# A change to a kernel

A Trainium2 kernel in raw Bass. Each change is traced through the code before it is run; then its result is given, and at the end why.

## The inputs

From the reference program:

~~~python
D_MODEL = 1024
BATCH = 1
SEQ = 512
DEPTH = 2
GRID_W = 64
CTX_LEN = 256
HEAD_DIM = 64
N_HEADS_A = 8
N_KV_A = 2
N_HEADS_B = 8
N_KV_B = 2
BRANCH_WIDTH = 512
CONV_K = 3
WINDOW = 128
Q_BLOCK = 128
N_BRANCH = 3
N_EXPERTS = 16
EXPERT_HIDDEN = 1024
CAPACITY_FACTOR = 2
ROPE_BASE = 10000.0
EPS = 1e-6
NEG_INF = -1e30
KV_A = N_KV_A * HEAD_DIM
KV_B = N_KV_B * HEAD_DIM
KV_END = 2 * KV_A + 2 * KV_B
OFF_QA = KV_END
OFF_QB = OFF_QA + N_HEADS_A * HEAD_DIM
OFF_CONV = OFF_QB + N_HEADS_B * HEAD_DIM
OFF_GATE = OFF_CONV + 3 * BRANCH_WIDTH
PROJ_WIDTH = OFF_GATE + N_BRANCH * D_MODEL
DEPTH_2 = 1
A_HEAD_DIM = 64
A_HEADS_PER_GROUP = 4
A_GROUPS = ((128, 1), (512, 4), (2048, 16))
A_HEADS = A_HEADS_PER_GROUP * len(A_GROUPS)
A_WIDTH = A_HEADS * A_HEAD_DIM
A_OUT = A_HEADS_PER_GROUP * A_HEAD_DIM
A_ROT_DIM = A_HEAD_DIM // 4
A_ROPE_THETA = 500000.0
B_HEADS = 8
B_NOPE = 64
B_ROPE = 32
B_QK = B_NOPE + B_ROPE
B_V = 64
B_Q_RANK = 512
B_KV_RANK = 256
B_ROPE_THETA = 10000.0
def setup_inputs(seed=0):
    out = dict(first_inputs(seed))
    for name, value in second_inputs(seed + 1).items():
        if name != "x":
            out[name + "_2"] = value
    return out
def setup_inputs(seed=0):
    import zlib
    import numpy as np
    out = dict(_drawn_inputs(seed))
    spreads = {}
    factors = {'g_mix': 3.532,
     'g_ffn': 4.627,
     'qg_a': 8.0,
     'kg_a': 8.0,
     'qg_b': 8.0,
     'kg_b': 8.0,
     'sink_b': 8.0,
     'b_gate_2': 64.0,
     'mla_q_norm_2': 22.68,
     'norm_mix_pre_2': 6.072,
     'mla_kv_norm_2': 8.0,
     'w_o_a_2': 3.127,
     'norm_mix_post_2': 8.0,
     'norm_mlp_pre_2': 8.0,
     'norm_mlp_post_2': 21.702}
    for name, (base, spread) in spreads.items():
        noise = np.random.default_rng([zlib.crc32(name.encode()), seed]).standard_normal(out[name].shape)
        drawn = base * np.exp(spread * noise) if base else spread * noise
        out[name] = __import__('jax').numpy.asarray(drawn.astype(out[name].dtype))
    for name, factor in factors.items():
        out[name] = (out[name] * factor).astype(out[name].dtype)
    return out
~~~

## The kernel

This version passes the check below. Parts that the changes do not touch are left out, as marked.

~~~python
from contextlib import ExitStack
import numpy as np
import concourse.bass as bass
from concourse import mybir
F32 = mybir.dt.float32
BF16 = mybir.dt.bfloat16
F32R = mybir.dt.float32r
U32 = mybir.dt.uint32
ALU = mybir.AluOpType
ACT = mybir.ActivationFunctionType
AX = mybir.AxisListType.X
D = 1024
NX = 512
NC_ = 256
T0 = NX + NC_
KD = 8
NE = 16
# ... lines 18 to 58 left out
    at, off = {}, 0
    for n, a in parts.items():
        at[n] = (off, a.shape[1])
# ... lines 62 to 71 left out
    def up(self, stage, *name):
        self.n += 1
        assert self.settled or (stage, name) not in self.value
        self.value[stage, name] = self.n
        return self.sem, 1
    def at(self, stage, *name):
        return self.sem, self.value[stage, name] if self.settled else 1
class Banks:
    def __init__(self, tiles):
        self.tiles, self.of, self.held = tiles, {}, {}
# ... lines 82 to 84 left out
    def take(self, key, *freed):
        tile, when = self.queue.pop(0)
        self.queue.append((tile, freed))
        self.of[key] = tile
        return tile, when
    def hold(self, key, *freed):
        tile, when = self.queue.pop(0)
        self.held[key] = (tile, freed)
        self.of[key] = tile
# ... lines 94 to 97 left out
    def then_inc(self, sem, by):
        return self
    def wait_ge(self, sem, value):
        return self
    def matmul(self, *a, **k):
        return self
# ... lines 104 to 109 left out
    def wait_ge(self, sem, value):
        if self.counts.get(id(sem), 0) < value:
            self.counts[id(sem)] = value
            self.e.wait_ge(sem, value)
# ... lines 114 to 129 left out
        self.tensor_copy, self.tensor_reduce, self.reciprocal = e.tensor_copy, e.tensor_reduce, e.reciprocal
# ... lines 131 to 135 left out
        self.pieces, self.units, self.n, self.unit, self.plain, self.heads = [], [], 0, {}, {}, set()
    def split(self, name, cols, *pieces):
        first, size = self.n, 0
        for srcs, many in pieces:
# ... lines 140 to 142 left out
        self.unit[name] = len(self.units)
# ... lines 144 to 152 left out
        self.first = first or range(len(aps))
    def add(self, srcs, many, kind, what):
        s = self.first[self.n] if self.n < len(self.aps) else (self.n - len(self.aps)) % self.turn
        self.n += 1
        self.count[s] += 16 * len(srcs)
        return s, srcs, many, kind, what, (self.sems[s], self.count[s])
# ... lines 159 to 172 left out
def build(nc, I, cst, cmask, crope, at, out):
    ctx = ExitStack()
    with ctx:
        def sb(name, cols, dt=F32):
            return ctx.enter_context(nc.sbuf_tensor(name, [128, cols], dt))
        def sem(name):
            return ctx.enter_context(nc.semaphore(name))
# ... lines 180 to 185 left out
        tmp = sb("tmp", 5632)
# ... lines 187 to 195 left out
        eps = sb("eps", 1)
        wr = sb("wr", 256)
        sm = sb("sm", 64)
# ... lines 199 to 201 left out
        whole = ctx.enter_context(nc.psum_tensor("ps", [128, 4096], F32))
        bank = Banks([whole[:, 1024 * i:1024 * i + 1024] for i in range(4)])
# ... lines 204 to 206 left out
        s_c, s_m, s_x, s_r, s_out, s_rows, s_sk, s_cr = (
            sem(n) for n in ("s_c", "s_m", "s_x", "s_r", "s_out", "s_rows", "s_sk", "s_cr"))
# ... lines 209 to 222 left out
        p_pt, p_xt, p_mod, p_modt, dn, p_bo, p_n, a_hd, a_sc, a_tr, a_pv, p_br, p_rt, p_xs, e_in, e_tr, e_dn, e_cb, p_out = signals(
            "p_pt", "p_xt", "p_mod", "p_modt", "dn", "p_bo", "p_n", "a_hd", "a_sc", "a_tr", "a_pv", "p_br", "p_rt", "p_xs",
            "e_in", "e_tr", "e_dn", "e_cb", "p_out")
        c_st, c_mod, hi, c_xh, c_ev, c_sq, c_ln, c_ex, n_sq, n_ln, n_rs, a_ex, a_pt, a_rb, g_sg, r_act, c_xs, e_si, e_y, c_out = signals(
            "c_st", "c_mod", "hi", "c_xh", "c_ev", "c_sq", "c_ln", "c_ex", "n_sq", "n_ln", "n_rs", "a_ex", "a_pt", "a_rb", "g_sg",
            "r_act", "c_xs", "e_si", "e_y", "c_out")
        d_st, d_mod, d_md, lo, d_y, d_xl, d_sw, d_z, d_s, d_o, d_cv, a_rm, a_ng, a_su, a_rc, a_tl, a_ov, d_wg, d_xo, r_dve, e_hb, e_ht, e_st, d_lz, d_ff, d_an, d_out = signals(
            "d_st", "d_mod", "d_md", "lo", "d_y", "d_xl", "d_sw", "d_z", "d_s", "d_o", "d_cv", "a_rm", "a_ng", "a_su", "a_rc", "a_tl", "a_ov",
            "d_wg", "d_xo", "r_dve", "e_hb", "e_ht", "e_st", "d_lz", "d_ff", "d_an", "d_out")
        l_rc, l_na, l_ma, l_an = signals("l_rc", "l_na", "l_ma", "l_an")
# ... lines 233 to 250 left out
        def expert_memory(l):
            m = Mem()
            m.stack = ctx.enter_context(ExitStack())
            if l:
                m.hbuf = AR(10240, 2048)
                m.stack.enter_context(nc.sbuf_tensor("early1", [128, EARLY[1] * SLOT], F32))
                m.taken = m.stack.enter_context(nc.sbuf_tensor("taken1", [128, 4096], F32))[:, :].rearrange("p (b d) -> p b d", b=4)
                return m
            m.hbuf = m.stack.enter_context(nc.sbuf_tensor(f"hbuf{l}", [128, 1536], F32))
            m.GC = m.stack.enter_context(nc.sbuf_tensor("gc", [128, 2048], F32R))[:, :].rearrange("p (g t) -> p g t", g=8)
            m.yc = m.stack.enter_context(nc.sbuf_tensor("yc", [128, 2048], F32R))[:, :]
            m.stack.enter_context(nc.sbuf_tensor("apart", [128, 512], F32))
# ... lines 263 to 265 left out
        MD, ME, MO = [None] * 3, [None] * 2, [None] * 2
# ... lines 267 to 270 left out
        with nc.sbuf_tensor("ada", [128, 12288], F32) as ada:
# ... lines 272 to 321 left out
        GX = gx[:, :].rearrange("p (g t) -> p g t", g=8)
        YX = [[[y[:, 1024 * j:1024 * j + 1024] for j in (0, 1)] for y in ys] for ys in ((y0, y1), (y2, y3))]
        LISTS = [[AR(R2 + 768 * i, 768) for i in range(4)], [AR(10240 + 512 * i, 512) for i in range(4)]]
        affT = aff[:, 0:96].rearrange("p (t e) -> p t e", t=6)
        TAKE, PICK = aff[:, 96:112].bitcast(U32), aff[:, 112:144]
# ... lines 327 to 399 left out
        def expert_loads(l):
            found = []
            def add(name, src, *freed):
                srcs = [(lambda b: b, src.rearrange("(p k) n -> p (k n)", k=2)) if l else
                        (lambda b: b.rearrange("p (k n) -> p k n", k=2), src.rearrange("(k p) n -> p k n", p=128))]
                if l and len(found) == STRIPS:
                    srcs = [(lambda b: b, src.rearrange("(p k) (q n) -> p (k q) n", k=2, q=4))]
                found.append((name, ES[l].add(srcs, SLOT, "plain", freed)))
# ... lines 408 to 411 left out
            def down(p):
                for f2 in range(4):
                    for x in (0, 1):
                        add(("dn", p, f2, x), I["w_e_down"][l][2 * p + x][256 * f2:256 * f2 + 256, :], e_dn, f"e{l}", p, f2)
# ... lines 416 to 448 left out
        WX = [mixer_weights(0), mixer_weights(1), None]
        EL = [expert_loads(0), None]
        for i, of in enumerate(ES[1].sems):
# ... lines 452 to 454 left out
        WX[2] = second_weights()
# ... lines 456 to 459 left out
        def halves_of(X, u):
            first, last, cols, size = X.units[u]
# ... lines 462 to 464 left out
        def split_pieces(X, u):
            first, last = X.units[u][:2]
# ... lines 467 to 476 left out
        def act_high(e, X, u, only=None):
            if u >= len(X.units):
                return
            m = MD[int(X.key[1])]
            for q, (s, srcs, many, kind, what, arrived) in split_pieces(X, u)[slice(None) if only is None else slice(only, only + 1)]:
                e.wait_ge(*arrived)
                if q > 1:
                    e.wait_ge(*multiplied(X, q - 2))
                o = 1024 * (q % 2)
                e.activation(in_heads(X, u, m.WH[:, o:o + many]), heads_of(X, u, halves.aps[s], many), ACT.Copy).then_inc(*hi.up(X.key, q))
        def dve_low(e, X, u, only=None):
# ... lines 488 to 495 left out
        def sp_dense(e, X, before, between={}):
# ... lines 497 to 505 left out
        def pe_linear3(e, X, name, M, T, key, *freed, low=None):
            u = X.unit[name]
            m = MD[int(X.key[1])]
            wh, wl = halves_of(X, u)
# ... lines 510 to 520 left out
        def pe_values3(e, X, name, chunks, low, key, *freed, behind=None):
            u = X.unit[name]
            m = MD[int(X.key[1])]
            wh, wl = halves_of(X, u)
            bufs = []
# ... lines 526 to 530 left out
            first = X.units[u][0]
# ... lines 532 to 555 left out
        def pe_aside(e, X, name, what, M, kn, o, last, key, *freed):
            u = X.unit[name]
            m = MD[int(X.key[1])]
            wh, wl = halves_of(X, u)
# ... lines 560 to 615 left out
        def dve_gain(e, pair, many=2):
# ... lines 617 to 660 left out
        def dve_fold(e, pair):
# ... lines 662 to 667 left out
            e.tensor_tensor(o, ps, b.unsqueeze(3).broadcast_to([128, 4, 4, many]), ALU.add).then_inc(*d_mod.up("mod", pair, 1))
            if n2 != 1:
                dve_gain(e, pair, many)
        def act_square(e, stage, k, src, T, bufs, total=None, seen=lambda t: t):
            if total is None:
                if k > 1:
                    e.wait_ge(*p_n.at(stage, k - 2))
                dst = bufs[k % 2]
            elif k == 0:
                dst = total
            else:
                if k > 2:
                    e.wait_ge(*l_na.at(stage, k - 2))
                dst = bufs[(k - 1) % 2]
            e.activation(seen(dst[:, 0:T]), src, ACT.Square).then_inc(*n_sq.up(stage, k))
        def pool_square(e, stage, k, T, bufs, total):
# ... lines 684 to 694 stand in the diff
            def add(src, first=False, last=False):
# ... lines 696 to 708 stand in the diff
                e.wait_ge(*w)
        def pe_square(e, stage, k, kn, T, sq):
            ps = bank.of["norm", stage]
            e.wait_ge(*n_sq.at(stage, k))
            for a, b in segs(T):
                i = e.matmul(ps[:, a:b], ones[:, :], sq[:, a:b], start=k == 0, stop=k == kn - 1)
            i.then_inc(*p_n.up(stage, k))
        def pe_total(e, stage, kn, T, total, last):
            pe_norm_take(e, stage)
            ps = bank.of["norm", stage]
            e.wait_ge(*l_na.at(stage, kn - 2))
            for a, b in segs(T):
                e.matmul(ps[:, a:b], ones[:, :], total[:, a:b], start=True, stop=False)
            e.wait_ge(*n_sq.at(stage, kn - 1))
            for a, b in segs(T):
                i = e.matmul(ps[:, a:b], ones[:, :], last[:, a:b], start=False, stop=True)
            i.then_inc(*p_n.up(stage, kn - 1))
        def act_rstd(e, stage, kn, T, n):
            r = rst[:, 0:T]
            e.wait_ge(*p_n.at(stage, kn - 1))
            e.activation(r, bank.of["norm", stage][:, 0:T], ACT.Ln, bias=eps[:, 0:1], scale=1.0 / n).then_inc(*n_ln.up(stage))
            e.wait_ge(*n_ln.at(stage))
            e.activation(r, r, ACT.Exp, scale=-0.5).then_inc(*n_rs.up(stage))
# ... lines 732 to 746 left out
        SUMS = sm[:, 32:38]
        VALUE = lambda h: KD // len(PARTS) * h
        def act_start(e):
# ... lines 750 to 757 left out
            for c in range(6):
# ... lines 759 to 761 left out
                e.activation(tmp[:, 2304 * (c % 2):2304 * (c % 2) + 1024], xload[:, c, :], ACT.Square,
                             accum_out=SUMS[:, c:c + 1]).then_inc(*n_sq.up("n0", c))
# ... lines 764 to 788 left out
            e.tensor_copy(PT[:, 0:128], bank.of["bias"][:, 0:128]).then_inc(*d_st.up("st", "bias"))
# ... lines 790 to 808 left out
            e.tensor_scalar(less[:, :], sink[:, :], -1.0, None, ALU.mult).then_inc(*d_st.up("st", "less"))
            e.wait_ge(s_m, 16)
            e.tensor_copy(MB[:, :], AR(R2, NMASK)).then_inc(*d_st.up("st", "mask"))
# ... lines 812 to 856 left out
        def act_split_mod(e, l, k):
            m, X = MD[l], WX[l]
            for w, (a, b) in enumerate(segs(T0)):
                e.wait_ge(*d_y.at(X.key, k, w))
                e.activation(m.XH[:, k, a:b], raw2[k % 2][:, a:b], ACT.Identity,
                             bias=mcol(l, 0, k, w)).then_inc(*c_xh.up(X.key, "mod", k, w))
# ... lines 863 to 910 left out
        def dve_rope(e, stage, n, T, M, sin, dst, lo_, normed, swap=SWAP16):
# ... lines 912 to 1060 left out
                e.tensor_scalar(ng, mx, -s["scale"], None, ALU.mult).then_inc(*a_ng.up(A.stage, i))
# ... lines 1062 to 1064 left out
                e.scalar_tensor_tensor(out=f(ng), in0=f(mx), scalar=-s["scale"], in1=less, op0=ALU.mult, op1=ALU.min).then_inc(*a_ng.up(A.stage, i))
                e.wait_ge(*a_ng.at(A.stage, i))
                e.tensor_tensor(f(A.small(i, 3)), f(ng), sk, ALU.add).then_inc(*a_ng.up(A.stage, i, "sink"))
        def act_soft(e, A, i):
# ... lines 1069 to 1072 left out
            src, dst = A.units(i, A.scores(i)), A.units(i, A.P[i % 3])
            for u in range(s["U"]):
                e.activation(dst[:, u], src[:, u], ACT.Exp, bias=A.small(i, 1)[:, u:u + 1], scale=s["scale"],
                             accum_out=A.small(i, 2)[:, u:u + 1]).then_inc(*a_ex.up(A.stage, i, u))
# ... lines 1077 to 1095 left out
        def load_sides(A, i, n):
            blocks, dst, shape = A.steps[i][0]["loads"][n]
            ps = turned.of[A.stage, i, n][:, 0:128 * len(blocks)]
            return dst, (ps.rearrange("p (c q) -> p c q", q=128) if shape is None else ps.rearrange("p (g c q) -> p g c q", g=shape, q=128))
        def act_turn(e, A, i):
# ... lines 1101 to 1103 left out
            dst, src = load_sides(A, i, 0)
            e.wait_ge(*a_tr.at(A.stage, i, 0))
            e.activation(dst, src, ACT.Copy).then_inc(*a_pt.up(A.stage, i))
        def dve_turn(e, A, i):
# ... lines 1108 to 1110 left out
            for n in range(1, A.last_load(i) + 1):
                dst, src = load_sides(A, i, n)
# ... lines 1113 to 1116 left out
        def pe_product(e, A, g):
            pv = A.groups[g]["pv"]
            first = A.ends[g - 1] + 1 if g else 0
# ... lines 1120 to 1143 left out
        def pe_attention(e, A):
# ... lines 1145 to 1151 left out
            for i in range(n):
                last = A.last_load(i)
# ... lines 1154 to 1192 left out
        def mixer_attention(l):
# ... lines 1194 to 1196 left out
            for br in (0, 1):
                for c in range(4):
# ... lines 1199 to 1204 left out
                    for part in range(2):
                        PT = PTB[:, len(groups) % 2]
                        steps = []
                        for qb in (2 * part, 2 * part + 1):
# ... lines 1209 to 1226 left out
                            apart = (1, len(prods)) if third is not None else (None, None)
# ... lines 1228 to 1240 left out
                    if l == 0:
# ... lines 1242 to 1245 left out
                        both = tuple(t.unsqueeze(2).broadcast_to([128, 2, 2]) for t in sinks) if br else None
# ... lines 1247 to 1269 left out
        def pe_branch0(e, br, d, dd, freed):
            X = WX[0]
            u = X.unit["b", br, d]
            wh, wl = halves_of(X, u)
# ... lines 1274 to 1435 left out
        def pe_choice(e, l):
# ... lines 1437 to 1451 left out
            for k in range(KD):
                for a, b, cap, c0, c1 in sides:
                    e.matmul(lg[:, 16 * c0:16 * c1].rearrange("p (c e) -> p c e", e=16), modv[:, l, 24 + k, c0 // 4:c0 // 4 + 1].broadcast_to([128, 128]),
                             wrv[:, l, k].unsqueeze(1).broadcast_to([128, c1 - c0, 16]), start=k == 0 and c0 == 0, stop=False,
                             skip_group_check=True)
# ... lines 1457 to 1459 left out
            for n, of in enumerate((A1v[:, 1, 1, :, 0], modv[:, 1, 24:32, 0]) if l else ()):
                for j in (0, 1):
                    for h in (0, 1):
                        o = 520 + 8 * n + j
                        i = e.matmul(lg[64 * h:64 * h + 64, o:o + 7:2], ident[:, j:128:2], of[:, h:8:2], start=False, stop=True,
                                     skip_group_check=True)
# ... lines 1466 to 1475 left out
            for a, b, cap, c0, c1 in sides:
                r = 8 * c0
                for c in range(c0, c1):
                    i = e.matmul(ps[r:r + 16, 128 * (c - c0):128 * (c - c0) + 128], affT[:, c, :], ident, start=c == c0, stop=True,
                                 skip_group_check=True)
# ... lines 1481 to 1529 left out
        def act_rows(e, l, n, half=0):
# ... lines 1531 to 1537 left out
            for k in range(4 * half, 4 * half + 4) if l else range(KD):
                if l:
                    e.activation(XS1[:, n % 4, k], tile[:, 128 * (k % 4):128 * (k % 4) + 128], ACT.Identity, bias=RS1[:, 8 + k:9 + k],
                                 scale=RS1[:, k:k + 1]).then_inc(*c_xs.up(st, n, k))
                    continue
                for w, (a, b) in enumerate(((0, 64), (64, 96))):
                    e.activation(XS0[:, n % 4, k, a:b], tile[:, 128 * k + a:128 * k + b], ACT.Identity, bias=mcol(0, 3, k, w),
                                 scale=A1v[:, 0, 1, k, w:w + 1]).then_inc(*c_xs.up(st, n, *((k,) if w else (k, "x"))))
# ... lines 1546 to 1562 left out
        def dve_choice(e, l):
# ... lines 1564 to 1599 left out
            for r in range(8):
                p = 48 if l == 0 and r < 4 else 16
                dst = (W0, W1)[r % 2]
# ... lines 1603 to 1620 left out
                e.tensor_copy(TAKE[0:64, :], ps[0:64, 0:16]).then_inc(*r_dve.up(st, "take", "x"))
                e.tensor_scalar(TAKE[64:96, :], ps[64:96, 512:528], float(NX), None, ALU.add).then_inc(*r_dve.up(st, "take"))
                e.tensor_copy(PICK[:, 16:32], ps[:, 528:544]).then_inc(*r_dve.up(st, "pick", "c"))
            else:
                e.tensor_copy(TAKE[:, 0:8], ps[:, 16:24]).then_inc(*r_dve.up(st, "take"))
            e.tensor_copy(PICK[:, 0:16], ps[:, 16:32]).then_inc(*r_dve.up(st, "pick"))
        MANY = NE // 2
# ... lines 1628 to 1633 left out
        HW0 = [tmp[:, 4096 + 768 * i:4864 + 768 * i] for i in range(2)]
        HW1 = [tmp[:, 4096 + 512 * i:4608 + 512 * i] for i in range(3)]
# ... lines 1636 to 1653 left out
        def back_tile(l, p, k):
            if l:
                t = PC[:, 512 * (k % 2):512 * (k % 2) + 512]
                return t, None
            t = P3 if k % 2 else (P0, P1)[(JOB["dn", p] + (2 if p < MANY - 1 else 1)) % 2]
            return t[:, 0:512], t[:, 512:768]
# ... lines 1660 to 1662 left out
        def dve_gates(e, l):
# ... lines 1664 to 1666 left out
            for p in range(MANY):
                e.tensor_scalar(GX[:, p, :], K("iota"), PICK[:, p:p + 1], None, ALU.is_equal).then_inc(*d_lz.up(st, "gx", p))
# ... lines 1669 to 1671 left out
            for g in range(MANY):
                for h in (0, 1):
                    r, p = slice(64 * h, 64 * h + 64), ctx_pair(g // 2, g % 2, h)
                    e.tensor_scalar(MO[0].GC[r, g, :], K("iota")[r, 0:NC_], PICK[r, 16 + p:17 + p], None,
                                    ALU.is_equal).then_inc(*d_lz.up(st, "gc", g, h))
        def pe_back(e, l, p, norm=None):
            st = f"e{l}"
            pairs = batch(l, p)
# ... lines 1680 to 1702 stand in the diff
                i.then_inc(*e_cb.up(st, p, k))
            if p == MANY - 1:
                pe_squares_tail(e, f"n{l + 1}", SUMMED[l], T0 - NC_ * l, norm_bufs(l), norm_total(l))
        SUMMED = (5, 4)
# ... lines 1707 to 1713 stand in the diff
                e.wait_ge(*e_hb.at("e1", NE - 1))
            else:
                e.wait_ge(*e_st.at("e0", MANY - 1))
        def dve_back(e, l, p):
            st = f"e{l}"
            for k in range(KD):
                e.wait_ge(*e_cb.at(st, p, k))
                x, c = back_tile(l, p, k)
                if c is not None:
                    e.scalar_tensor_tensor(out=XT[:, k, 512:768], in0=c, scalar=mcol(l, 5, k, 1), in1=XT[:, k, 512:768],
                                           op0=ALU.mult, op1=ALU.add).then_inc(*d_xo.up(st, p, k, "c"))
                e.scalar_tensor_tensor(out=XT[:, k, 0:512], in0=x, scalar=mcol(l, 5, k, 0), in1=XT[:, k, 0:512],
                                       op0=ALU.mult, op1=ALU.add).then_inc(*d_xo.up(st, p, k))
# ... lines 1727 to 1848 left out
        def act_outer(e, l, p):
# ... lines 1850 to 1852 left out
            e.activation(YX[l][p % 2][0], ps[:, :], ACT.Copy, scale=PICK[:, 8 + p:9 + p]).then_inc(*e_y.up(st, p))
            if l == 0:
                for h in (0, 1):
                    r = ctx_rows(p, h)
                    e.activation(YC[p // 2 % 2][0][r, 512 * h:512 * h + 512], pc[r, :], ACT.Copy,
                                 scale=PICK[r, 24 + p:25 + p]).then_inc(*e_y.up(st, p, "c", h))
        def act_experts(e, l):
            st = f"e{l}"
            for x in range(NE):
# ... lines 1862 to 1869 left out
                if l and x // 2 + 1 < MANY:
                    act_rows(e, l, x // 2 + 1, x % 2)
                act_silu(e, l, x)
                if x % 2 == 0 and x:
                    act_outer(e, l, x // 2 - 1)
            if l == 0:
# ... lines 1876 to 1889 stand in the diff
            pa, pb = main(("in", x)), side(("in", x))
            e.wait_ge(*e_si.at(st, x))
            if l:
                h = HW1[x % 3]
                e.tensor_tensor(h, h, pa[:, 512:1024], ALU.mult).then_inc(*e_hb.up(st, x))
            else:
                hx, hc = HW0[x % 2][:, 0:512], HW0[x % 2][:, 512:768]
                e.tensor_tensor(hx, hx, pa[:, 512:1024], ALU.mult).then_inc(*e_hb.up(st, x, 0))
                e.wait_ge(*e_si.at(st, x, "c"))
                e.tensor_tensor(hc, hc, pb[:, 256:512], ALU.mult).then_inc(*e_hb.up(st, x))
# ... lines 1900 to 1912 left out
        def dve_outer(e, l, p):
# ... lines 1914 to 1916 left out
            hi_, lo_ = YX[l][p % 2]
            e.scalar_tensor_tensor(out=lo_, in0=ps[:, :], scalar=PICK[:, 8 + p:9 + p], in1=hi_.bitcast(F32), op0=ALU.mult,
                                   op1=ALU.subtract).then_inc(*e_st.up(st, *((p,) if l else (p, "x"))))
            if l == 0:
                for h in (0, 1):
# ... lines 1922 to 1924 left out
                    e.scalar_tensor_tensor(out=YC[p // 2 % 2][1][r, o], in0=pc[r, :], scalar=PICK[r, 24 + p:25 + p],
                                           in1=YC[p // 2 % 2][0][r, o].bitcast(F32), op0=ALU.mult,
                                           op1=ALU.subtract).then_inc(*e_st.up(st, *((p,) if h else (p, "c"))))
        def dve_experts(e, l):
# ... lines 1929 to 1935 left out
                p = x // 2 - 1
                if x % 2 == 0 and x:
                    dve_outer(e, l, p)
                if x % 2 and p >= 0 and batch(l, p):
                    dve_back(e, l, p)
# ... lines 1941 to 1946 stand in the diff
            e.wait_ge(s_hs, 160 if l else 96)
            e.wait_ge(*r_dve.at(st, "take"))
            for n in range(MANY if l else NE):
                if n >= m:
                    e.wait_ge(*p_xs.at(st, n - m, l))
                p = 128 if l else 96
                e.indirect_dma_start(MO[l].taken[0:p, n % m], None, h2d[l],
                                     bass.IndirectOffsetOnAxis(ap=TAKE[0:p, n:n + 1], axis=0)).then_inc(s_g[n % m], 16)
            for k in range(1, SUMMED[l]):
                pool_square(e, f"n{l + 1}", k, T0 - NC_ * l, norm_bufs(l), norm_total(l))
# ... lines 1957 to 1963 left out
        PD = AR(Z + 11264, 2048), AR(Z + 13312, 2048)
        OA = ch(17408, 2)
        KH, QH, VH = ch(2048, 8), ch(6144, 8), AR(Z + 10240, 2048).rearrange("p (c d) -> p c d", c=4)
        QC, KV, KP, OB = ch(12288, 4), ch(14336, 2), ch(15360, 1), ch(15360, 4)
        MX, FO, FF = ch(2048, 8), ch(6144, 8), ch(0, 32)
# ... lines 1969 to 1975 stand in the diff
            for k in range(KD):
                e.wait_ge(*d_y.at(stage, k))
                e.activation(x2.XH[:, k, 0:NX], raw2[k % 2][:, 0:NX], ACT.Copy).then_inc(*c_xh.up(stage, k))
        def dve_split_gain(e, stage, base):
            def low(k):
                e.wait_ge(*c_xh.at(stage, k))
                e.tensor_tensor(x2.XL[:, k, 0:NX], raw2[k % 2][:, 0:NX], x2.XHf[:, k, 0:NX], ALU.subtract).then_inc(*d_xl.up(stage, k))
            for k in range(KD):
                if k > 1:
                    e.wait_ge(*d_xl.at(stage, k - 2))
                e.scalar_tensor_tensor(out=runs(raw2[k % 2][:, 0:NX]), in0=X_(k), scalar=colB(base + k), in1=runs(rst[:, 0:NX]),
                                       op0=ALU.mult, op1=ALU.mult).then_inc(*d_y.up(stage, k))
# ... lines 1988 to 1990 left out
        def dilated_attention():
            groups = []
            PTD = AR(Z + 11264, 6144).rearrange("p (b c q) -> p b c q", b=2, c=12)
            for c in (0, 1):
                val = lambda g, j, h: VD[:, j, 256 * g + 64 * (2 * c + h):256 * g + 64 * (2 * c + h) + 64]
                for part in (0, 1):
                    PT = PTD[:, len(groups) % 2]
                    steps = []
                    for b, r in enumerate((2 * part, 2 * part + 1)):
# ... lines 2000 to 2033 left out
        def pe_second(e):
# ... lines 2035 to 2089 left out
            pe_total(e, "no", KD, NX, tmp[:, 2304:2816], sqr[0])
            pe_norm_take(e, "nf")
            def back_take(c):
                ps, when = bank.take(("back", c), c_out.at("fin", "back", 3) if c == 3 else d_out.at("fin", "back", c))
                for w in when:
                    e.wait_ge(*w)
            def back(k, c):
                e.wait_ge(*(l_an if k % 2 else d_an).at("no", "x", k))
                i = e.transpose(bank.of["back", c][:, k * 128:(k + 1) * 128], X_(k)[:, c], ident)
                if k == KD - 1:
                    i.then_inc(*p_out.up("back", c))
            for c in range(3):
                back_take(c)
            for k in range(KD):
                for c in range(3):
                    back(k, c)
                pe_square(e, "nf", k, KD, NX, sqr[k % 2])
            back_take(3)
            for k in range(KD):
# ... lines 2109 to 2139 stand in the diff
            for c in range(12):
                act_high(e, X2, c + 1)
                act_rope_in(e, "ra", c, NX, 128, 1.0, dn.at("x2", X2.unit["a", c]), False)
            for n in range(3):
                act_high(e, X2, X2.unit["v", n] + 1)
                e.wait_ge(*dn.at("x2", X2.unit["v", n]))
                e.activation(VD[:, :, 256 * n:256 * n + 256], bank.of[("x2", "v", n), 0].rearrange("p (c d) -> p c d", c=4),
                             ACT.Copy).then_inc(*c_ev.up("x2", "v", n))
            e.wait_ge(*d_o.at("ra", 11))
            act_attention(e, AD)
            for c in range(6):
                if c < 4:
                    act_high(e, X2, X2.unit["c", c] + 1)
# ... lines 2153 to 2155 left out
                e.activation((QC[:, c, :] if c < 4 else KV[:, c - 4, :]), bank.of["x2", "c", c][:, 0:NX], ACT.Copy).then_inc(*c_ev.up("x2", "c", c))
                if c == 3:
                    act_high(e, X2, X2.unit["c", 4] + 1)
# ... lines 2159 to 2161 left out
                if c == 4:
                    act_high(e, X2, X2.unit["c", 5] + 1)
# ... lines 2164 to 2216 left out
            for k in range(KD):
                e.wait_ge(*(l_an if k % 2 else d_an).at("no", "x", k))
                act_square(e, "nf", k, X_(k), NX, sqr, seen=runs)
            act_rstd(e, "nf", KD, NX, D)
            e.dma_start(gain, I["norm_mlp_post_2"].rearrange("(o n) -> o n", o=1).broadcast_to([128, D])).then_inc(s_sk, 16)
            act_split_gain(e, "ffgain")
            def ahead(f):
                e.wait_ge(*d_ff.at("ff", f))
                if f > 9:
                    e.wait_ge(*dn.at("x2", X2.unit["f2", f - 8]))
                elif f > 1:
                    e.wait_ge(*dn.at("x2", X2.unit["f1", 31]))
                e.activation(ff_tile(x2.XH, f), halved(FF[:, f, :], f), ACT.Copy).then_inc(*c_xh.up("ff", f))
            for f in range(32):
                act_high(e, X2, X2.unit["f1", f] + 1)
# ... lines 2232 to 2235 left out
                if f == 0:
                    e.wait_ge(*p_out.at("back", 3))
                    e.activation(BACK[3], quarters(bank.of["back", 3]), ACT.Copy).then_inc(*c_out.up("fin", "back", 3))
            for f in range(2, 4):
                ahead(f)
            for f in range(32):
# ... lines 2242 to 2258 stand in the diff
                e.scalar_tensor_tensor(out=dst[:, k, :], in0=dst[:, k, :], scalar=colB(base + k), in1=rst[:, 0:NX],
                                       op0=ALU.mult, op1=ALU.mult).then_inc(*d_an.up(stage, k))
        def dve_add_normed(e, sig, stage, src, base):
            e.wait_ge(*n_rs.at(stage[0]))
            for k in range(KD):
                if k > 1:
                    e.wait_ge(*(l_an if k % 2 else sig).at(stage[1], "x", k - 2))
                y = raw2[k % 2][:, 0:NX]
                e.scalar_tensor_tensor(out=y, in0=src(k), scalar=colB(base + k), in1=rst[:, 0:NX], op0=ALU.mult,
                                       op1=ALU.mult).then_inc(*sig.up(stage[1], "y", k))
                if k % 2 == 0:
                    e.wait_ge(*sig.at(stage[1], "y", k))
                    e.tensor_tensor(X_(k), X_(k), runs(y), ALU.add).then_inc(*sig.up(stage[1], "x", k))
        def pool_add_normed(e, sig, stage):
            for k in range(1, KD, 2):
                e.wait_ge(*sig.at(stage, "y", k))
                e.tensor_tensor(X_(k), X_(k), runs(raw2[k % 2][:, 0:NX]), ALU.add).then_inc(*l_an.up(stage, "x", k))
        def dve_second(e):
            def out_low(d):
                e.wait_ge(*c_xh.at("out", d))
                e.tensor_tensor(x2.XL[:, d, 0:NX], MX[:, d, :], x2.XHf[:, d, 0:NX], ALU.subtract).then_inc(*d_xl.up("out", d))
            e.wait_ge(*n_rs.at("n2"))
            dve_split_gain(e, "gain", 16)
# ... lines 2282 to 2323 left out
                        e.tensor_tensor(g if br else MX[:, dd, :], g, bank.of["x2", "b", br, dd][:, 0:NX], ALU.mult).then_inc(*d_wg.up("x2", t))
# ... lines 2325 to 2329 left out
                e.tensor_copy(FO[:, d, :], bank.of["x2", "o", d][:, 0:NX]).then_inc(*d_xo.up("x2", d))
            dve_add_normed(e, d_an, ("no", "no"), lambda k: FO[:, k, :], 24)
            for c in range(3):
                e.wait_ge(*p_out.at("back", c))
                e.tensor_copy(BACK[c], quarters(bank.of["back", c])).then_inc(*d_out.up("fin", "back", c))
            e.wait_ge(*n_rs.at("nf"))
            e.wait_ge(*l_an.at("no", "x", 7))
            dve_split_gain(e, "ffgain", 32)
            def ahead(f):
                e.wait_ge(*c_xh.at("ff", f))
                e.tensor_tensor(ff_tile(x2.XL, f), halved(FF[:, f, :], f), ff_tile(x2.XHf, f), ALU.subtract).then_inc(*d_xl.up("ff", f))
            for f in range(32):
                dve_low(e, X2, X2.unit["f1", f] + 1)
                e.wait_ge(*c_ev.at("x2", "f1", f))
                e.tensor_tensor(FF[:, f, :], FF[:, f, :], FF[:, f, :], ALU.mult).then_inc(*d_ff.up("ff", f))
                if 2 < f < 5:
                    ahead(f - 3)
            for f in range(2, 4):
                ahead(f)
            for f in range(32):
                dve_low(e, X2, X2.unit["f2", f] + 1)
# ... lines 2351 to 2365 stand in the diff
                pool_rope(e, "ra", c, 128, rope[:, 0])
            pool_rope(e, "rp", 0, 96, rope[:, 2])
            for h in range(8):
                pool_rope(e, "ru", h, 96, rope[:, 2])
            for d in range(KD):
                e.wait_ge(*d_wg.at("x2", 8 + d))
                e.tensor_tensor(MX[:, d, :], MX[:, d, :], work[(8 + d) % 5][:, 0:NX], ALU.add).then_inc(*l_ma.up("x2", 8 + d))
# ... lines 2373 to 2381 stand in the diff
                pe_proj(e, l)
                projected(e, l)
                pe_attention(e, AT[l])
                attended(e, l)
                pe_merge(e, l)
# ... lines 2387 to 2418 left out
        def sp_experts(e, l):
            X = WX[l]
            last = {}
# ... lines 2422 to 2470 left out
        def sp_program(e):
# ... lines 2472 to 2481 left out
            def after_experts(l):
                last = {}
                for name, x in EL[l]:
                    last[x[0]] = x[4]
                def wait(e, s):
                    f = last[(RING1[0] if l else 0) + s // 2]
                    e.wait_ge(*f[0].at(*f[1:]))
                return wait
            sp_dense(e, WX[0], mods_first)
            sp_experts(e, 0)
            first = lambda X, name: next(p for p, x in enumerate(X.pieces) if x[3:5] == ("split", X.units[X.unit[name]][0]))
            sp_dense(e, WX[1], after_experts(0), {first(WX[1], ("g", 0, 5)): sp_queries, first(WX[1], ("g", 1, 5)): sp_first_branch,
                                                  first(WX[1], ("g", 2, 5)): sp_last_branch})
            sp_experts(e, 1)
            def ropes(e):
                e.wait_ge(*d_xo.at("e1", 7, KD - 1))
# ... lines 2498 to 2507 stand in the diff
            s.settled, s.n = True, 0
        bank.start([()] * 4)
        block = ctx.enter_context(nc.Block())
        @block.tensor
        def _(e):
# ... lines 2513 to 2538 left out
    c, at, masks, rope = constants()
# ... lines 2540 to 2547 left out
~~~

## The check

Each version is built for the chip and then run in the instruction-level simulator with its race detector on. The run must end, and the outputs must be finite and agree with the reference within bounds. A version can fail by a data race, a semaphore race, a deadlock, NaN or inf, wrong values, a read of memory that it has not written, or a refusal by the build. The simulator fills memory that was never written with NaN and refuses most reads of bytes that still belong to an earlier tile.

## Change 1, to the kernel above

~~~diff
--- before.py
+++ after.py
@@ -684,11 +684,17 @@
             e.wait_ge(*n_sq.at(stage, k))
             if k > 1:
                 e.wait_ge(*l_na.at(stage, k - 1))
-            e.tensor_tensor(total[:, 0:T], total[:, 0:T], bufs[(k - 1) % 2][:, 0:T], ALU.add).then_inc(*l_na.up(stage, k))
+            e.tensor_tensor(total[:, 0:T], total[:, 0:T], bufs[(k - 1) % len(bufs)][:, 0:T], ALU.add).then_inc(*l_na.up(stage, k))
+        def dve_last_squares(e, stage, T, bufs):
+            e.wait_ge(*n_sq.at(stage, KD - 1))
+            one, other = tail_buf(bufs, KD - 1)[:, 0:T], tail_buf(bufs, KD - 2)[:, 0:T]
+            e.tensor_tensor(one, one, other, ALU.add).then_inc(*d_an.up(stage, "last squares"))
+        def tail_buf(bufs, k):
+            return bufs[(k - 1) % len(bufs)]
         def act_square_tail(e, stage, k, many, src, T, bufs, total, seen=lambda t: t):
-            if k > 2:
-                e.wait_ge(*(l_na.at(stage, k - 2) if k - 2 < many else p_n.at(stage, k - 2)))
-            dst = bufs[(k - 1) % 2] if k else total
+            if k > len(bufs):
+                e.wait_ge(*l_na.at(stage, k - len(bufs)))
+            dst = tail_buf(bufs, k) if k else total
             e.activation(seen(dst[:, 0:T]), src, ACT.Square).then_inc(*n_sq.up(stage, k))
         def pe_squares_tail(e, stage, many, T, bufs, total):
             ps = bank.of["norm", stage]
@@ -696,13 +702,13 @@
                 for a, b in segs(T):
                     i = e.matmul(ps[:, a:b], ones[:, :], src[:, a:b], start=first, stop=last)
                 return i
-            e.wait_ge(*n_sq.at(stage, many))
-            add(bufs[(many - 1) % 2], first=True).then_inc(*p_n.up(stage, many))
+            for k in range(many, KD - 2):
+                e.wait_ge(*n_sq.at(stage, k))
+                add(tail_buf(bufs, k), first=k == many)
             e.wait_ge(*l_na.at(stage, many - 1))
             add(total)
-            for k in range(many + 1, KD):
-                e.wait_ge(*n_sq.at(stage, k))
-                add(bufs[(k - 1) % 2], last=k == KD - 1).then_inc(*p_n.up(stage, k))
+            e.wait_ge(*d_an.at(stage, "last squares"))
+            add(tail_buf(bufs, KD - 1), last=True).then_inc(*p_n.up(stage, KD - 1))
         def pe_norm_take(e, stage):
             ps, when = bank.take(("norm", stage), n_ln.at(stage))
             for w in when:
@@ -1680,23 +1686,32 @@
             if p == MANY - 1:
                 pe_norm_of(e, l)
             e.wait_ge(*e_y.at(st, p))
-            e.wait_ge(*e_st.at(st, p))
+            apart = l == 0 and p == MANY - 1
+            e.wait_ge(*(e_st.at(st, p, "x") if apart else e_st.at(st, p)))
             e.wait_ge(*d_lz.at(st, *(("gx", MANY - 1) if l else ("gc", MANY - 1, 1))))
             if l == 0:
                 x = min(2 * p + 2, NE - 1)
                 e.wait_ge(*c_xs.at(st, min(2 * p + 5, NE - 1), 7))
                 e.wait_ge(*e_ht.at(st, x))
                 e.wait_ge(*e_si.at(st, x, "hc"))
+            def latent(k):
+                x, c = back_tile(l, p, k)
+                for n, q in enumerate(pairs):
+                    for j in (0, 1):
+                        i = e.matmul(x, YX[l][q % 2][j][:, 128 * k:128 * k + 128], GX[:, q, :], start=n == 0 and j == 0,
+                                     stop=q == p and j == 1)
+                return i
             for k in range(KD):
                 x, c = back_tile(l, p, k)
                 if k > 1:
                     e.wait_ge(*d_xo.at(st, p, k - 2))
                 elif l and p:
                     e.wait_ge(*d_xo.at(st, p - 1, KD - 1))
-                for n, q in enumerate(pairs):
-                    for j in (0, 1):
-                        i = e.matmul(x, YX[l][q % 2][j][:, 128 * k:128 * k + 128], GX[:, q, :], start=n == 0 and j == 0,
-                                     stop=q == p and j == 1)
+                if not (apart and k == 1):
+                    i = latent(k)
+                if apart and k == 0:
+                    latent(1)
+                    e.wait_ge(*e_st.at(st, p))
                 for j in (0, 1) if c is not None else ():
                     i = e.matmul(c, YC[p // 2 % 2][j][:, 128 * k:128 * k + 128], MO[0].GC[:, 2 * (p // 2) + k // 4, :], start=j == 0,
                                  stop=j == 1)
@@ -1707,7 +1722,8 @@
         def norm_total(l):
             return MO[1].hbuf[:, 1536:2048] if l else tmp[:, 4096:4864]
         def norm_bufs(l):
-            return [MO[l].hbuf[:, 768 * i:768 * i + 768] for i in range(2)]
+            both = [MO[l].hbuf[:, 768 * i:768 * i + 768] for i in range(2)]
+            return both + ([HW1[0], HW1[1]] if l else [HW0[1]])
         def pe_norm_of(e, l):
             bank.of["norm", f"n{l + 1}"] = P0 if l else PC
             if l:
@@ -1876,14 +1892,14 @@
                 act_flip(e, NE - 1)
             act_outer(e, l, MANY - 1)
             T = T0 - NC_ * l
+            e.activation(sm[:, 16:17], eps[:, 0:1], ACT.Ln, bias=eps[:, 0:1]).then_inc(*n_ln.up(st, "set"))
             for k in range(KD):
-                if k == 6:
-                    act_high(e, WX[l + 1], 0)
                 e.wait_ge(*d_xo.at(st, MANY - 1, k))
                 if l:
                     act_square_tail(e, "n2", k, SUMMED[1], X_(k), T, norm_bufs(l), norm_total(l), runs)
                 else:
                     act_square_tail(e, "n1", k, SUMMED[0], XT[:, k, 0:T], T, norm_bufs(l), norm_total(l))
+            act_high(e, WX[l + 1], 0)
             act_rstd(e, f"n{l + 1}", KD, T, D)
         def dve_inner(e, l, x):
             st = f"e{l}"
@@ -1941,6 +1957,7 @@
             dve_flip(e, l, NE - 1)
             dve_outer(e, l, MANY - 1)
             dve_back(e, l, MANY - 1)
+            dve_last_squares(e, f"n{l + 1}", T0 - NC_ * l, norm_bufs(l))
             dve_low(e, WX[l + 1], 0)
         def pool_experts(e, l):
             st, m = f"e{l}", 4 if l else 2
@@ -1969,7 +1986,7 @@
         quarters = lambda t: t.rearrange("p (a n) -> p a n", a=4)
         OUT, SQ = ([quarters(AR(Z + a + 1024 * c, 1024)) for c in range(4)] for a in (0, 8192))
         BACK = [XT[:, 0:4, NX:T0], XT[:, 4:8, NX:T0], quarters(AR(Z + 16384, 1024)), quarters(AR(Z + 17408, 1024))]
-        gain, ssq, scale = tmp[:, 4096:5120], sm[:, 0:4], sm[:, 8:12]
+        gain, ssq, scale, over = tmp[:, 4096:5120], sm[:, 0:6], sm[:, 8:12], sm[:, 24:28]
         X2 = WX[2]
         x2 = MD[2]
         def act_split_gain(e, stage):
@@ -2109,31 +2126,41 @@
                 back(k, 3)
             for f in range(32):
                 pe_linear3(e, X2, ("f1", f), 128, NX, ("x2", "f1", f), c_ev.at("x2", "f1", f), low=(lambda k: d_xl.at("ffgain", k)) if f == 0 else None)
-            for f in range(32):
+            def down(f, c, ns):
                 wh, wl = halves_of(X2, X2.unit["f2", f])
+                ps = bank.of["acc", c]
+                for p, (h, w) in enumerate(((x2.XH, wh), (x2.XH, wl), (x2.XL, wh))):
+                    for n in ns:
+                        i = e.matmul(ps[:, n:n + 512], ff_part(h, f)[c], w[:, 0, n:n + 512], start=f == 0 and p == 0, stop=f == 31 and p == 2,
+                                     skip_group_check=True)
+                return i
+            def down_ready(f):
                 e.wait_ge(*d_xl.at("ff", f))
                 e.wait_ge(*lo.at("x2", X2.units[X2.unit["f2", f]][1] - 1))
+            for f in range(30):
+                down_ready(f)
                 for c in range(4):
                     if f == 0:
-                        ps, when = bank.take(("acc", c), d_out.at("fin", "y", c))
+                        ps, when = bank.take(("acc", c), d_out.at("fin", "y", c) if c < 3 else d_out.at("fin", "y", 3, 512))
                         for w in when:
                             e.wait_ge(*w)
-                    ps = bank.of["acc", c]
-                    for p, (h, w) in enumerate(((x2.XH, wh), (x2.XH, wl), (x2.XL, wh))):
-                        for n in (0, 512):
-                            i = e.matmul(ps[:, n:n + 512], ff_part(h, f)[c], w[:, 0, n:n + 512], start=f == 0 and p == 0, stop=f == 31 and p == 2,
-                                         skip_group_check=True)
-                    if f == 31 and c < 3:
-                        i.then_inc(*p_out.up("acc", c))
+                    i = down(f, c, (0, 512))
                 i.then_inc(*dn.up("x2", X2.unit["f2", f]))
+            for c in range(3):
+                for f in (30, 31):
+                    if c == 0:
+                        down_ready(f)
+                    i = down(f, c, (0, 512))
+                i.then_inc(*p_out.up("acc", c))
+            for n in (0, 512):
+                down(30, 3, (n,))
+                down(31, 3, (n,)).then_inc(*p_out.up("acc", 3, n))
         def ff_part(t, f):
             return [aside(t, f)[:, c // 2, 128 * (c % 2):128 * (c % 2) + 128] if f < 2 else t[:, f % 8, 128 * c:128 * c + 128] for c in range(4)]
         def ff_tile(t, f):
             return aside(t, f) if f < 2 else t[:, f % 8, 0:NX]
         def halved(t, f):
             return t.rearrange("p (h t) -> p h t", h=2) if f < 2 else t
-        def multiplied_out(c):
-            return p_out.at("acc", c) if c < 3 else dn.at("x2", X2.unit["f2", 31])
         sqm = [tmp[:, 4096:4608], tmp[:, 4608:5120]]
         def act_second(e):
             act_split_gain(e, "gain")
@@ -2242,17 +2269,22 @@
                 act_high(e, X2, X2.unit["f2", f] + 1)
                 if f and f + 3 < 32:
                     ahead(f + 3)
-            e.activation(sm[:, 16:17], eps[:, 0:1], ACT.Ln, bias=eps[:, 0:1]).then_inc(*n_ln.up("set"))
-            for c in range(4):
-                e.wait_ge(*multiplied_out(c))
+            e.activation(sm[:, 16:17], eps[:, 0:1], ACT.Sqrt, bias=eps[:, 0:1]).then_inc(*n_ln.up("set"))
+            for c in range(3):
+                e.wait_ge(*p_out.at("acc", c))
                 e.activation(SQ[c], quarters(bank.of["acc", c]), ACT.Square, accum_out=ssq[:, c:c + 1]).then_inc(*n_sq.up("ne", c))
-            e.wait_ge(*n_sq.at("ne", 3))
-            e.activation(scale, ssq, ACT.Ln, bias=eps[:, 0:1], scale=1.0 / D).then_inc(*n_ln.up("ne"))
-            e.wait_ge(*n_ln.at("ne"))
-            e.activation(scale, scale, ACT.Exp, scale=-0.5).then_inc(*n_rs.up("ne"))
-            e.wait_ge(*d_out.at("fin", "y", 0))
-            e.wait_ge(*n_rs.at("ne"))
-            e.activation(OUT[0], OUT[0], ACT.Copy, scale=scale[:, 0:1]).then_inc(*c_out.up("fin", "z", 0))
+                e.wait_ge(*n_sq.at("ne", c))
+                e.activation(scale[:, c:c + 1], ssq[:, c:c + 1], ACT.Sqrt, bias=eps[:, 0:1], scale=1.0 / D).then_inc(*n_ln.up("ne", c))
+            for n in (0, 512):
+                e.wait_ge(*p_out.at("acc", 3, n))
+                e.activation(SQ[3][:, n // 256:n // 256 + 2], quarters(bank.of["acc", 3])[:, n // 256:n // 256 + 2], ACT.Square,
+                             accum_out=ssq[:, 3 + n // 512:4 + n // 512]).then_inc(*n_sq.up("ne", 3, n))
+                if n == 0:
+                    e.wait_ge(*n_sq.at("ne", 3, 0))
+                    e.activation(ssq[:, 5:6], ssq[:, 3:4], ACT.Identity, bias=eps[:, 0:1], scale=1.0 / D).then_inc(*n_ln.up("ne", 3, 0))
+            e.wait_ge(*n_ln.at("ne", 3, 0))
+            e.wait_ge(*n_sq.at("ne", 3, 512))
+            e.activation(scale[:, 3:4], ssq[:, 4:5], ACT.Sqrt, bias=ssq[:, 5:6], scale=1.0 / D).then_inc(*n_ln.up("ne", 3))
         def dve_norm(e, stage, dst, kn, base):
             e.wait_ge(*n_rs.at(stage))
             for k in range(kn):
@@ -2351,15 +2383,36 @@
                 if f and f + 3 < 32:
                     ahead(f + 3)
             e.wait_ge(s_sk, 16)
-            for c in range(4):
+            def inverse(c):
+                e.wait_ge(*n_ln.at("ne", c))
+                e.reciprocal(over[:, c:c + 1], scale[:, c:c + 1]).then_inc(*d_out.up("fin", "over", c))
+                e.wait_ge(*d_out.at("fin", "over", c))
+            part = lambda t, n: t[:, n // 256:n // 256 + 2]
+            def gained(c):
                 e.wait_ge(*n_sq.at("ne", c))
                 e.tensor_tensor(OUT[c], quarters(bank.of["acc", c]), quarters(gain), ALU.mult).then_inc(*d_out.up("fin", "y", c))
-            e.wait_ge(*n_rs.at("ne"))
+            def gained_half(n):
+                e.wait_ge(*n_sq.at("ne", 3, n))
+                e.tensor_tensor(part(OUT[3], n), part(quarters(bank.of["acc", 3]), n), part(quarters(gain), n),
+                                ALU.mult).then_inc(*d_out.up("fin", "y", 3, n))
+            def summed(c):
+                inverse(c)
+                e.wait_ge(*d_out.at("fin", "y", c))
+                e.scalar_tensor_tensor(out=OUT[c], in0=OUT[c], scalar=over[:, c:c + 1], in1=BACK[c], op0=ALU.mult,
+                                       op1=ALU.add).then_inc(*d_out.up("fin", "out", c))
+            for c in (0, 1):
+                gained(c)
+                summed(c)
+            gained(2)
+            gained_half(0)
+            summed(2)
+            gained_half(512)
             e.wait_ge(*c_out.at("fin", "back", 3))
-            for c in range(1, 4):
-                e.wait_ge(*d_out.at("fin", "y", c))
-                e.scalar_tensor_tensor(out=OUT[c], in0=OUT[c], scalar=scale[:, c:c + 1], in1=BACK[c], op0=ALU.mult,
-                                       op1=ALU.add).then_inc(*d_out.up("fin", "out", c))
+            inverse(3)
+            for n in (0, 512):
+                e.wait_ge(*d_out.at("fin", "y", 3, n))
+                e.scalar_tensor_tensor(out=part(OUT[3], n), in0=part(OUT[3], n), scalar=over[:, 3:4], in1=part(BACK[3], n), op0=ALU.mult,
+                                       op1=ALU.add).then_inc(*d_out.up("fin", "out", 3, n))
         def pool_second(e):
             e.wait_ge(s_cr, 16)
             for c in range(12):
@@ -2373,9 +2426,6 @@
             for k in range(1, KD - 1):
                 pool_square(e, "no", k, NX, sqr, tmp[:, 2304:2816])
             pool_add_normed(e, d_an, "no")
-            e.wait_ge(*d_out.at("fin", "back", 0))
-            e.wait_ge(*c_out.at("fin", "z", 0))
-            e.tensor_tensor(OUT[0], OUT[0], BACK[0], ALU.add).then_inc(*l_an.up("fin", "out", 0))
         def pe_program(e):
             pe_start(e)
             for l in (0, 1):
@@ -2498,10 +2548,13 @@
                 e.dma_start(AR(Z, 2048), crope[:, 0:2048]).then_inc(s_cr, 16)
             sp_dense(e, WX[2], after_experts(1), {6: ropes})
             ov = out[0].rearrange("(i r) (a n) -> i r a n", r=4, a=4)
-            for c in (1, 2, 3, 0):
-                e.wait_ge(*(d_out if c else l_an).at("fin", "out", c))
+            for c in range(3):
+                e.wait_ge(*d_out.at("fin", "out", c))
                 e.dma_start(ov[:, c], OUT[c]).then_inc(s_out, 16)
-            e.wait_ge(s_out, 64)
+            for n in (0, 512):
+                e.wait_ge(*d_out.at("fin", "out", 3, n))
+                e.dma_start(ov[:, 3, n // 256:n // 256 + 2], OUT[3][:, n // 256:n // 256 + 2]).then_inc(s_out, 16)
+            e.wait_ge(s_out, 80)
         for count in (pe_program, act_program, dve_program, pool_program):
             count(Tally())
         for s in SIG:
~~~

### Trace

1. Hunks in order.
- Tail squares: `pool_square` and `act_square_tail` use `len(bufs)`. New `dve_last_squares` and `tail_buf`; `pe_squares_tail` is rewritten (signals n_sq, l_na, d_an, p_n).
- `pe_back`: `latent(k)` and an `apart` order for l=0, p=7 (PSUM P0/P1, P3).
- `norm_bufs`: adds HW0[1] (l=0) or HW1[0], HW1[1] (l=1), all in `tmp`.
- `act_experts`: early Ln into sm[16:17]; `act_high` moves after the squares.
- `dve_experts`: calls `dve_last_squares`.
- `gain, ssq, scale, over`: sm columns 4:6 and 24:28 are new.
- `pe_second`: f=30 and 31 run token block by token block; the last block runs by halves.
- `act_second`: Sqrt per block. DVE: reciprocal, products and sums per block.
- Pool loses the OUT[0] add; SP makes five stores and waits for 80.

2. Tail slots, l=0: many=5, three buffers. `tail_buf` gives k=1→0, 2→1, 3→2, 4→0, 5→1, 6→2, 7→0. `if k > len(bufs)` makes k=4 wait for l_na 1, k=5 for 2, k=6 for 3 and k=7 for 4. Pool produces l_na 1..4 (`range(1, SUMMED[l])`), and each wait names the last reader of the slot. k=5 is read by PE from slot 1, which no later k takes. Closed.

3. Tail slots, l=1: many=4, four buffers. k=1→0, 2→1, 3→2, 4→3, 5→0, 6→1, 7→2. k=5,6,7 wait for l_na 1,2,3, all produced. PE reads k=4 (slot 3) and k=5 (slot 0), and nothing rewrites them in this tail. Stage "no" passes two-element `sqr` to `pool_square`, where `% len(bufs)` is still `% 2`.

4. PE sums. l=0: `range(5, 6)` adds k=5 with start, then total after l_na 4, then slot 0 with stop. Slot 0 holds squares 7+6 after `d_an.at(stage, "last squares")`. Indices 0..4, 5, 6, 7 are counted once each. l=1 starts at k=4, adds k=5, total 0..3, and 6+7. For T=768 the segments lie in separate 2 KiB banks if `segs` cuts at 512, and each gets its own start. `act_rstd` waits for p_n 7, which is still raised. The only waits for the dropped p_n increments were in the old `act_square_tail`, which no longer has them.

5. Can DVE, ACT and PE wait in a ring here? `dve_last_squares` waits for n_sq 7; ACT k=7 waits for `d_xo(st, 7, 7)`, raised in the `dve_back` just before it. PE has issued all the back products of `pe_back` by then. `dve_low` follows and needs `act_high`, now after the squares, which waits for a load and not for this `dve_low`. No ring.

6. New scratch in `tmp`. HW0[1] is columns 4864:5632, the end of the 5632-wide tensor; the total is 4096:4864, so they are disjoint. Expert 15 was its last h. Could its readers still run when ACT writes k=3? That write follows `d_xo(e0, 7, 3)`, from `e_cb`, from PE work after `e_ht.at(st, 15)`. The tail of expert 15 is therefore behind it. For l=1, HW1[0] and HW1[1] are 4096:4608 and 4608:5120, last used by experts 15 and 13; the squares follow p=7's back products, which depend on those experts' outputs. The l=1 total is in hbuf 1536:2048, so it is separate. `act_high` writes a WH of 2048 columns, which cannot fit in the 768 columns after 4864; its placement is left out, but before the change it already ran beside the total at 4096:4864.

7. `runs`: for l=1 all squares pass through `seen`, so every slot and the total hold the same column order; the DVE and Pool adds are plain. Consistent.

8. `pe_back`, l=0, p=7. The early wait is `e_st.at(st, p, "x")`, a name that `dve_outer` raises. latent(0) and latent(1) go out, then the full `e_st(7)` wait, then c for k=0. At k=1 the latent product is skipped and c follows, with `i` rebound to c's matmul, so e_cb 1 covers both. Could latent(1) reach P3 sooner than allowed? k=1 had no wait of its own, and all head waits (c_xs, e_ht, e_si) still precede it. `pe_norm_of`, called before, itself waits for `e_st.at("e0", MANY - 1)`, so even the weakened wait loosens nothing. x and c occupy 0:512 and 512:768, different banks.

9. Early Ln: `sm[:, 16:17]` from `eps`, key ("e0"/"e1", "set"), distinct from ("set"). RS1 and the attention scratch are placed in left-out lines; the printed sm views 0:6, 8:12, 24:28 and 32:38 avoid column 16.

10. Down product. f=0..29 keep all blocks and raise dn. f=30 and 31 raise none: who asked for them? `ahead(31)` asks for f2 23. Each unit has 1024 columns per half; with one piece per unit, `multiplied(X, q - 2)` for f=31 asks for unit 29, which is raised. `multiplied_out` is deleted with its users. `act_high` beyond the last unit returns at `u >= len(X.units)`.

11. Is everything for f=30 and 31 live together? WH alternates `1024 * (q % 2)`, so two adjacent units hold both halves, and nothing follows them. XH slots f%8 are 6 and 7, last written for 30 and 31. `down_ready` runs for both at c=0. Start is only at f=0, p=0 for each bank, stop at f=31; no product is lost: 30 + 2 for every c, and for c=3 each n gets both f.

12. PSUM at the end. Block c has a 1024-wide tile, two banks. ACT squares block c after `p_out("acc", c)` while PE works on other tiles. For c=3, n=0 is the first bank and n=512 the second; PE writes the second while ACT reads `[:, 0:2]` of `quarters`, columns 0:512. DVE reads each block or half after its n_sq, so after ACT's read. No two engines meet in a bank.

13. Does OUT or SQ overwrite FF too early? Those writes follow acc 0, which follows `down_ready(31)`, so all `ahead` reads of FF are complete. XH lives beside FF, so PE's later reads are elsewhere.

14. Scalars. ssq 0..2 by block, 3 and 4 by half. Column 5 = ssq3/D + eps after n_sq; then sqrt(ssq4/D + column 5) after both waits. `over` is its reciprocal, written and waited for (`"over", c`) before use as a scalar, as the Trainium skill's VectorE page demands for same-engine reads. Its ScalarE page also keeps Rsqrt off in favour of Sqrt and a VectorE reciprocal. BACK[0..2] are DVE's earlier writes, covered by the later d_out count; BACK[3] is awaited by c_out.

15. DVE order: 0, 1, gained 2, half 0, summed 2, half 512, inverse 3. ACT produces n_ln 2 before squares of half 0, and neither waits for DVE. No ring. The acc takes use `("y", 3, 512)`, which is raised.

16. Stores: three blocks and two halves, 5 × 16 = 80, each after its d_out. Block 0 now comes from DVE, and its Pool add and `"z", 0` signal vanish together with their waiters.

17. Weighing: no fault was found. The riskiest access is ACT's square into HW0[1] at k=3, closed by `e.wait_ge(*d_xo.at(st, MANY - 1, k))` behind `e_ht.at(st, 15)`. What remains is left-out placement of sm and WH. A pass is forecast.

Verdict before the run: it passes the check (chance of passing: 87 in 100).

### Result

The version passed the check. It also gave the right result on a Trainium2 chip.

## Why change 1 passed

A near version failed with a data race:

~~~text
PsumBankConflict: PSUM bank conflict (core 0): Activation READ(ps) and the earlier DVE READ(ps) both use PSUM bank 4, partitions 0-31, and nothing orders them: the earlier instruction is DVE instruction #2054 and engine Activation is only synchronized with DVE instructions through #2053.
Prior Instruction I-24948 : DVE TensorTensor wait:S[p_out]>=5 out=[dt.float32@arena_set+6144:[[24576, 128], [1, 1024]]] in=[dt.float32@ps_set+2048:[[4096, 128], [1, 1024]], dt.float32@tmp_set+4096:[[5632, 128], [1, 1024]]] op=AluOpType.mult  update:S[d_out]++1
[cut]
~~~

From that version to this one:

~~~diff
--- before.py
+++ after.py
@@ -2388,16 +2388,24 @@
                 e.reciprocal(over[:, c:c + 1], scale[:, c:c + 1]).then_inc(*d_out.up("fin", "over", c))
                 e.wait_ge(*d_out.at("fin", "over", c))
-            for c in range(3):
-                e.wait_ge(*p_out.at("acc", c))
+            part = lambda t, n: t[:, n // 256:n // 256 + 2]
+            def gained(c):
+                e.wait_ge(*n_sq.at("ne", c))
                 e.tensor_tensor(OUT[c], quarters(bank.of["acc", c]), quarters(gain), ALU.mult).then_inc(*d_out.up("fin", "y", c))
+            def gained_half(n):
+                e.wait_ge(*n_sq.at("ne", 3, n))
+                e.tensor_tensor(part(OUT[3], n), part(quarters(bank.of["acc", 3]), n), part(quarters(gain), n),
+                                ALU.mult).then_inc(*d_out.up("fin", "y", 3, n))
+            def summed(c):
                 inverse(c)
                 e.wait_ge(*d_out.at("fin", "y", c))
                 e.scalar_tensor_tensor(out=OUT[c], in0=OUT[c], scalar=over[:, c:c + 1], in1=BACK[c], op0=ALU.mult,
                                        op1=ALU.add).then_inc(*d_out.up("fin", "out", c))
-            part = lambda t, n: t[:, n // 256:n // 256 + 2]
-            for n in (0, 512):
-                e.wait_ge(*p_out.at("acc", 3, n))
-                e.tensor_tensor(part(OUT[3], n), part(quarters(bank.of["acc", 3]), n), part(quarters(gain), n),
-                                ALU.mult).then_inc(*d_out.up("fin", "y", 3, n))
+            for c in (0, 1):
+                gained(c)
+                summed(c)
+            gained(2)
+            gained_half(0)
+            summed(2)
+            gained_half(512)
             e.wait_ge(*c_out.at("fin", "back", 3))
             inverse(3)
~~~

The place that could most easily break is a finished `acc` tile in PSUM, which two engines read: ACT squares it and DVE multiplies it by `gain`. Both are ready once PE raises `p_out`. In this version DVE waits for ACT's square: `e.wait_ge(*n_sq.at("ne", c))`, and `n_sq.at("ne", 3, n)` for each half of block 3. The kernel before the change also multiplied after `n_sq.at("ne", c)`.

The near version waited instead on `p_out.at("acc", c)`, the event ACT waits for. Its message names a DVE TensorTensor with `wait:S[p_out]>=5`. Four "back" increments precede, so the fifth is `acc` 0. Its PSUM operand starts at column 2048, and 2048/512 = bank 4. The Activation read is likely block 0's Square; the message does not print that instruction.

The rule comes from the message and from the Trainium skill's PSUM page: unordered accesses by two engines to one bank and quadrant can collide, two reads included, at disjoint columns too. Halving block 3 is safe because columns 0:512 and 512:1024 are separate banks. On a chip the near version would likely raise `PSUM_COLLISION` and may return wrong data; not run.

The trace in hindsight. The forecast was right. Step 12 decided it: "DVE reads each block or half after its n_sq, so after ACT's read" is the ordering whose absence the near version shows. Step 17 ranked the HW0[1] square as riskiest instead, an access also closed by printed waits. Steps resting on left-out lines or a guess: 3 (length of `sqr`), 4 (where `segs` cuts), 5 (pieces of unit 0, `dve_low`), 6 (place of `WH`), 8 (place of `P0`, `P1` and `P3`), 9 (RS1 and other users of `sm`), 10 (`multiplied`, one piece per unit), 11 (the low halves) and 13 (place of `XH`). The pass settles these for the simulator, and the chip run gave the right result.

To carry over. When a change reorders the end of a PSUM accumulation, check that two engines reading the same finished bank are ordered with each other, not merely both ordered after the TensorE write.
